# A change to a kernel

A Trainium2 kernel in raw Bass. Each change is traced through the code before it is run; then its result is given, and at the end why.

## The inputs

From the reference program:

~~~python
D_MODEL = 1024
BATCH = 1
SEQ = 512
DEPTH = 2
GRID_W = 64
CTX_LEN = 256
N_MIXERS = 4
GROUP_WIDTH = D_MODEL // N_MIXERS
MIX_WIDTH = N_MIXERS * GROUP_WIDTH
HEAD_DIM = 64
D_FF = 4 * D_MODEL
EPS = 1e-6
NEG_INF = -1e30
ROPE_BASE = 10000.0
DA_HEADS = GROUP_WIDTH // HEAD_DIM
DA_QK_DIM = HEAD_DIM // 2
DA_V_DIM = HEAD_DIM
DA_Q_BLOCK = 128
HG_HEADS = 4
HG_DK = GROUP_WIDTH // HG_HEADS
HG_DV = GROUP_WIDTH // HG_HEADS
HG_CHUNK = 64
NA_HEADS = GROUP_WIDTH // HEAD_DIM
NA_KH = 8
NA_KW = 16
NA_Q_BLOCK_W = 16
NA_BAND_W = 2 * NA_KW
SW_HEADS = GROUP_WIDTH // HEAD_DIM
SW_KV_HEADS = 2
SW_GROUPS = SW_HEADS // SW_KV_HEADS
SW_WINDOW = 128
SW_BLOCK = 128
IN_SIZES = (GROUP_WIDTH, GROUP_WIDTH, GROUP_WIDTH,
            GROUP_WIDTH, GROUP_WIDTH, GROUP_WIDTH, GROUP_WIDTH, GROUP_WIDTH,
            GROUP_WIDTH, GROUP_WIDTH, GROUP_WIDTH,
            SW_HEADS * HEAD_DIM, SW_KV_HEADS * HEAD_DIM, SW_KV_HEADS * HEAD_DIM)
IN_COLS = sum(IN_SIZES)
def setup_inputs(seed: int = 0) -> dict:
    key = jax.random.key(seed)
    ks = jax.random.split(key, 24)
    def nrm(k, shape, s):
        return s * jax.random.normal(k, shape, jnp.float32)
    def gain(k, shape):
        return 1.0 + 0.02 * jax.random.normal(k, shape, jnp.float32)
    L = DEPTH
    return {
        'x': nrm(ks[0], (BATCH, SEQ, D_MODEL), 1.0),
        'c': nrm(ks[1], (BATCH, D_MODEL), 1.0),
        'ctx': nrm(ks[2], (BATCH, CTX_LEN, D_MODEL), 1.0),
        'c_ctx': nrm(ks[3], (D_MODEL,), 1.0),
        'w_mod': nrm(ks[4], (L, D_MODEL, 6 * D_MODEL), 0.5 * D_MODEL ** -0.5),
        'b_mod': nrm(ks[5], (L, 6 * D_MODEL), 0.01),
        'norm1_g': gain(ks[6], (L, D_MODEL)),
        'norm2_g': gain(ks[7], (L, D_MODEL)),
        'w_in': nrm(ks[8], (L, D_MODEL, IN_COLS), D_MODEL ** -0.5),
        'w_out': nrm(ks[9], (L, MIX_WIDTH, D_MODEL), MIX_WIDTH ** -0.5),
        'da_q_gain': gain(ks[10], (L, DA_QK_DIM)),
        'da_k_gain': gain(ks[11], (L, DA_QK_DIM)),
        'da_lambda': nrm(ks[12], (L, 4, DA_QK_DIM), 0.1),
        'da_sub_gain': gain(ks[13], (L, DA_V_DIM)),
        'hg_lb_logits': nrm(ks[14], (L, 2, GROUP_WIDTH), 0.5),
        'hg_out_gain': gain(ks[15], (L, HG_DV)),
        'na_q_gain': gain(ks[16], (L, HEAD_DIM)),
        'na_k_gain': gain(ks[17], (L, HEAD_DIM)),
        'na_rpb': nrm(ks[18], (L, NA_HEADS, 2 * NA_KH - 1, 2 * NA_KW - 1), 0.1),
        'sw_q_gain': gain(ks[19], (L, HEAD_DIM)),
        'sw_k_gain': gain(ks[20], (L, HEAD_DIM)),
        'sw_sink': nrm(ks[21], (L, SW_HEADS), 1.0),
        'w_ff1': nrm(ks[22], (L, D_MODEL, D_FF), D_MODEL ** -0.5),
        'w_ff2': nrm(ks[23], (L, D_FF, D_MODEL), D_FF ** -0.5),
    }
def setup_inputs(seed=0):
    import zlib
    import numpy as np
    out = dict(_drawn_inputs(seed))
    spreads = {}
    factors = {'norm1_g': 8.0,
     'norm2_g': 4.432,
     'da_q_gain': 8.0,
     'da_k_gain': 8.0,
     'da_lambda': 3.409,
     'da_sub_gain': 64.0,
     'hg_out_gain': 8.0,
     'na_q_gain': 8.0,
     'na_k_gain': 8.0,
     'na_rpb': 23.101,
     'sw_q_gain': 8.0,
     'sw_k_gain': 8.0,
     'sw_sink': 8.0}
    for name, (base, spread) in spreads.items():
        noise = np.random.default_rng([zlib.crc32(name.encode()), seed]).standard_normal(out[name].shape)
        drawn = base * np.exp(spread * noise) if base else spread * noise
        out[name] = jnp.asarray(drawn.astype(out[name].dtype))
    for name, factor in factors.items():
        out[name] = (out[name] * factor).astype(out[name].dtype)
    return out
~~~

## The kernel

This version passes the check below. Parts that the changes do not touch are left out, as marked.

~~~python
import math
from contextlib import ExitStack
import numpy as np
import concourse.bass as bass
from concourse import mybir
F32 = mybir.dt.float32
F32R = mybir.dt.float32r
U8 = mybir.dt.uint8
ALU = mybir.AluOpType
ACT = mybir.ActivationFunctionType
AX = mybir.AxisListType
P = 128
# ... lines 13 to 16 left out
DEPTH = 2
# ... lines 18 to 46 left out
def shape_constants():
# ... lines 48 to 56 left out
    for hd, cp, cc, cs in ((32, C_P32, C_CA, C_SA), (64, C_P64, C_CS, C_SS)):
# ... lines 58 to 63 left out
        f[:, cs:cs + LAT] = np.sin(ang)
# ... lines 65 to 90 left out
SEG_MAJOR = (("out", 0, 3), ("ff2", 0, 3, 3), ("ff1", 0, 0, 0), ("prj", 0, "NAq"),
             ("out", 1, 3), ("ff1", 1, 0, 0), ("prj", 1, "NAk"))
MOD_COL = (0, 1, 0, 0)
norm_segs = lambda l, which: (2, 3) if which == 2 and l == DEPTH - 1 else (1, 0)
def chunks_of(u):
    l = u[1]
    lat_only = l == DEPTH - 1
    if u[0] == "mod":
        return ["row", "turn"]
    if u in SEG_MAJOR:
        return [(ct, s) for s in norm_segs(u[1], 1 if u[0] in ("prj", "ff2") else 2) for ct in range(2)]
    if u[0] == "outB":
        return [(k, s) for k in range(2 * OUT_SPLIT) for s in range(1 if lat_only else 2)]
    if u[0] in ("outA", "out", "ff1", "ff2"):
        return [(ct, s) for ct in range(2) for s in range(1 if lat_only else 2)]
    if u[2] in ("DAv", "HGi"):
        return [("tok", tt) for tt in range(6)]
    if lat_only and u[2] in ("NAq", "SWq", "DAq", "HGg", "HGq"):
        return [(ct, 0) for ct in range(2)]
    return [(ct, s) for ct in range(2) for s in range(2)]
def fill_plan():
# ... lines 112 to 114 left out
    for l in range(DEPTH):
        tiles = 6 if l < DEPTH - 1 else 4
        for m, names, n in (("NA", ("SWq", "SWkv"), 2 * tiles), ("SW", ("DAq", "DAk", "DAv"), 2 * tiles),
                            ("DA", ("HGq", "HGi"), 4 * tiles), ("HG", (), 6 * tiles)):
            chunks = [(("prj", l, name), c) for name in names for c in chunks_of(("prj", l, name))]
# ... lines 120 to 166 left out
def dense_order():
    both, one = (0, 1), (1,)
    groups = []
    def whole(u):
        groups.extend((u, c, both) for c in chunks_of(u))
    for l in range(DEPTH):
# ... lines 173 to 189 left out
        for q in range(4):
            for kind in ("ff1", "ff2"):
# ... lines 192 to 196 left out
def build(nc, t):
# ... lines 198 to 211 left out
    def unit_dmas(u):
# ... lines 213 to 231 left out
        if kind == "ff1":
# ... lines 233 to 251 left out
    with ctx:
# ... lines 253 to 380 left out
        for which in (1, 2):
# ... lines 382 to 407 left out
        N = lambda u, c: group_no[u, c]
        k_tiles = lambda u: OUT_A if u[0] in ("outA", "outB") else KT
        out_chunks = lambda l: [(("outA", l, j), c) for j in range(OUT_SPLIT) for c in chunks_of(("outA", l, j))]
        def wait_used(eng, u):
            eng.wait_ge(group_done, N(u, "row" if u[0] == "mod" else chunks_of(u)[-1]) + 1)
        def wait_read(eng, u, n=None):
            if n is None:
                for n in sorted(N(u, c) for c in chunks_of(u)[-2:]):
# ... lines 416 to 493 left out
        ROPE = {"SW": (C_P64, C_CS, C_SS), "DA": (C_P32, C_CA, C_SA)}
# ... lines 495 to 536 left out
        def ff_index(l, q, j, c):
            s = 1 if l == DEPTH - 1 else 2
            extra = 2 if l == DEPTH - 1 and q + j else 0
            return (q * 4 + j) * 2 * s + extra + chunks_of(("ff1", l, q, j)).index(c)
        for m, l in UNITS:
            last_prj = {"NA": ("prj", l, "NAv"), "SW": ("prj", l, "NAv"), "DA": ("prj", l, "NAv")}[m]
            dense_before[m, l] = sum(group_bank[n] == 0 for n in range(N(last_prj, chunks_of(last_prj)[-1]) + 1))
# ... lines 544 to 691 left out
        def _(pe):
# ... lines 693 to 698 left out
            def warm(n, times):
                if group_turn[n]:
                    pe.wait_ge(bank_free[group_bank[n]], group_turn[n])
                for _ in range(times):
                    pe.matmul(bank(n), ident, cf[:, 0:512], start=True, stop=True)
            def dense(u, *cs, ready=None, part=range(KT)):
                s = split_no[u] % 2
                first = cs[0] == chunks_of(u)[0]
                for c in cs:
                    if part[0] == 0:
                        start_group(N(u, c))
                hi, lo = (hhi, hlo) if u[0] == "ff2" else (xhi, mix_lo if u[0] == "out" else xlo)
                for i in part:
# ... lines 712 to 716 left out
                    for c in cs:
                        if c[0] == "tok":
                            a, b = P * c[1], P * c[1] + P
                            out = bank(N(u, c))[:, 0:UC]
                            trips = ((hi[:, k, a:b], whi[:, s, k, :]), (hi[:, k, a:b], wlo[:, s, k, :]), (lo[:, k, a:b], whi[:, s, k, :]))
                        else:
                            ct, (a, b) = c[0], SEGS[c[1]]
                            out = bank(N(u, c))[:, 0:b - a]
# ... lines 725 to 729 left out
                        if i == KT - 1:
                            mm.then_inc(group_done, 1)
            def dense_out(u, c, ready=None, part=None):
                s = split_no[u]
                a_side = u[0] == "outA"
                first = c == chunks_of(u)[0]
                steps = range(OUT_A) if a_side else range(2)
                n = N(u, c)
                for i in part or steps:
                    if i == 0:
                        start_group(n)
                    k = MIX_ORDER[i if a_side else OUT_A + i]
                    if ready:
                        ready(i)
                    if first:
                        pe.wait_ge(lo_done, LO_PARTS * s + (i // 2 + 1 if a_side else 2 * i + 2))
                    a, b = SEGS[c[1]]
                    kw, w0 = (i, P * c[0]) if a_side else (OUT_SPLIT * i + c[0] // 2, P * (c[0] % 2))
                    wh, wl = whi[:, s % 2, kw, w0:w0 + P], wlo[:, s % 2, kw, w0:w0 + P]
                    high, low = mix_high(k)[:, a:b], mix_lo[:, k, a:b]
                    out = bank(n)[:, 0:b - a]
                    pe.matmul(out, wh, high, start=(i == 0), stop=False)
                    pe.matmul(out, wh, low, start=False, stop=False)
                    mm = pe.matmul(out, wl, high, start=False, stop=(i == steps[-1]))
                    if i == steps[-1]:
                        mm.then_inc(group_done, 1)
            def dense_unit(u, ready, between=None):
                cs = chunks_of(u)
                if u in SEG_MAJOR:
                    dense(u, *cs[:2], ready=ready, part=range(KT // 2))
                    if between:
                        between()
                    dense(u, *cs[:2], ready=ready, part=range(KT // 2, KT))
                    if u == ("prj", 0, "NAq"):
                        warm(N(u, cs[2]), 5)
                    elif u[0] == "prj":
                        warm(N(u, cs[2]), 3)
                    dense(u, *cs[2:], ready=lambda k: ready(KT + k))
                    return
                dense(u, *cs[:2], ready=ready)
                for c in cs[2:]:
                    dense(u, c)
            def modulation(u, c):
                n = N(u, c)
                start_group(n)
                if c == "row":
                    if index[u] == 0:
                        pe.wait_ge(*upto(0, "silu_done", 1))
                    pe.wait_ge(landed[index[u] % 2], landed_at[u])
                    for k in range(KT):
                        q = 32 * (k % 4)
                        mm = pe.matmul(bank(n)[q:q + 32, 0:UC], silu_c[:, k, :], raw[:, index[u] % 2, k, :],
                                       start=(k < 4), stop=(k >= KT - 4))
                else:
                    wait_read(pe, None, N(u, "row"))
                    for i in range(2):
                        mm = pe.matmul(bank(n)[:, 2 * i:2 * i + 2], mrow[:, P * i:P * i + P], cf[:, C_SEL:C_SEL + 2],
                                       start=True, stop=True)
                mm.then_inc(group_done, 1)
            def fill(slot):
                for u, c, a, b in slot:
                    if u[0] == "mod":
                        modulation(u, c)
                    else:
                        dense(u, c, part=range(a, b))
            def average(l, which, n, buffer, start, stop):
                a, b = SEGS[norm_segs(l, which)[n]]
                mm = pe.matmul(sp_[:, n, 0:b - a], cf[:, C_ONE:C_ONE + P], nsq[:, buffer, a:b], start=start, stop=stop)
                if stop:
                    mm.then_inc(ls(l, f"ms{which}"), 1)
                return mm
            def first_sums():
                first = N(("prj", 0, "NAq"), chunks_of(("prj", 0, "NAq"))[0])
                warm(first, 3)
                pe.wait_ge(*upto(0, "acc1", KT - 1))
                pe.wait_ge(*upto(0, "xt_copied", 2 * KT))
                for n in range(2):
                    average(0, 1, n, 0, True, True)
                warm(first, 5)
            def closing_unit(u, l, which):
# ... lines 810 to 817 stand in the diff
                mm.then_inc(ls(l, f"sq{which}_read"), 1)
                pe.wait_ge(*upto(l, f"sq{which}", KT - 1))
                average(l, which, 0, 1, False, False)
                pe.wait_ge(*upto(l, f"sq{which}", KT))
# ... lines 822 to 827 stand in the diff
                pe.wait_ge(*upto(l, f"sq{which}", KT + 2))
                average(l, which, 1, 0, False, True)
            def head_norms(m, l):
                tiles = tiles_of(m, l)
                last_tile = len(tiles) - 1
                def project(i):
                    n, ct, _ = tiles[i]
                    if i == 0:
                        dense_unit(("prj", l, n), lambda k: pe.wait_ge(*upto(l, "xn1", k + 1)),
                                   (lambda: last_sums(l, 1)) if l else None)
                    elif i >= 2:
                        for s, _ in enumerate(tile_segs(l, n)):
                            if m == "NA":
                                pe.wait_ge(*upto(l, "xn1", 2 * KT))
                            dense(("prj", l, n), (ct, s))
                def sums(i):
                    if m != "NA" and i == last_tile:
                        pe.wait_ge(*upto(l, m + "_sqd", 1))
                    else:
                        pe.wait_ge(*upto(l, m + "_sq", i + 1))
                    at, n, blocks = head_cols(m, l, i)
                    for b in range(blocks):
                        mm = pe.matmul(sp_[:, 0, at + n * b:at + n * b + n], squared(m, i)[:, P * b:P * b + P],
                                       cf[:, AVG[m]:AVG[m] + P:WIDE[m]], start=True, stop=True)
                    mm.then_inc(ls(l, m + "_ms"), 1)
                def spread(i):
                    pe.wait_ge(*upto(l, m + "_wide", i + 1))
                    if i >= 2:
                        pe.wait_ge(*upto(l, m + "_scaled", i - 1))
                    end = tile_len(l, tiles[i][0])
                    for b in range(end // P):
                        mm = pe.transpose(spread_out(i, end)[:, P * b:P * b + P], buf(m, "y")[:, i % 2, P * b:P * b + P], ident)
                    mm.then_inc(ls(l, m + "_rstd"), 1)
                def turn(i):
                    k = 1 if tiles[i][0][2] == "k" else 0
                    if i == 0:
                        pe.wait_ge(*upto(l, m + "_pgd", 1))
                    if i >= 2:
                        pe.wait_ge(*upto(l, m + "_rotread", i - 1))
                    pe.matmul((tp, op_)[i % 2][:, :], buf(m + "n", "pg")[:, k, :], buf(m, "xr")[:, tiles[i][2], 0:LAT],
                              start=True, stop=True).then_inc(ls(l, m + "_rot"), 1)
                def values(i):
                    if i == 1:
                        pe.wait_ge(*upto(l, "SW_vfree", 1))
                    for b in ((0, 1, 2, 3), (4, 5))[i]:
                        mm = pe.transpose(gp[:, 0, P * (b - 4 * i):P * (b - 4 * i) + P], buf("SW", "vt")[:, 0, P * b:P * b + P], ident)
                    mm.then_inc(ls(l, "SW_vturn"), 1)
                if m == "NA":
                    u = ("prj", l, "NAv")
                    for i in range(4):
                        project(i)
                        if i >= 1:
                            sums(i - 1)
                    sums(3)
                    dense(u, (0, 0))
                    spread(0)
                    spread(1)
                    dense(u, (0, 1))
                    spread(2)
                    spread(3)
                    dense(u, (1, 0))
                    dense(u, (1, 1))
                    wait_read(pe, u)
                    for i in range(9):
                        o = 8 * (0, 16, 32, 48, 8, 24, 40)[i] if i < 7 else LAT + P * (i - 7)
                        if i >= 2:
                            pe.wait_ge(*upto(l, "NA_vfree", i - 1))
                        for ct in range(2):
                            mm = pe.transpose((tp, op_)[i % 2][:, P * ct:P * ct + P], buf("NA", "vt")[:, ct, o:o + P], ident)
                        mm.then_inc(ls(l, "NA_vturn"), 1)
                    return
                wait_read(pe, ("prj", l, {"SW": "SWkv", "DA": "DAv"}[m]))
                if m == "SW":
                    pe.wait_ge(bank_free[0], dense_before[m, l])
                    values(0)
                turn(0)
                turn(1)
                sums(0)
                sums(1)
                if m == "DA":
# ... lines 908 to 917 left out
            def attention(m, l):
# ... lines 919 to 993 left out
                if m == "DA":
                    u = ("prj", l, "HGf0")
                    out_norm("DA", l, buf("DA", "y"), [lambda i=i: dense(u, chunks_of(u)[i]) for i in range(2)])
# ... lines 997 to 1014 left out
            def hgrn(l):
# ... lines 1016 to 1019 left out
                for name in ("HGf0", "HGf1", "HGg"):
                    u = ("prj", l, name)
                    for c in chunks_of(u)[2 if name == "HGf0" else 0:]:
# ... lines 1023 to 1051 left out
                slot0 = next((N(u, c) for slot in FILL["HG", l] for u, c, _, _ in slot))
                pe.wait_ge(*gupto("cumdone", 4))
                differences(0)
                warm(slot0, 2)
# ... lines 1056 to 1114 left out
                warm(N(*chunks[2 if last else 3]), 5 if last else 2)
# ... lines 1116 to 1173 left out
            for l in range(DEPTH):
# ... lines 1175 to 1180 left out
                for c in chunks_of(u):
                    dense_out(u, c, ready=lambda i: pe.wait_ge(*upto(l, "mixsplit", OUT_A + i + 1)))
                closing_unit(("out", l, OUT_SPLIT), l, 2)
                for q in range(4):
                    for j in range(4):
                        u = ("ff1", l, q, j)
                        if j == q == 0:
                            dense_unit(u, lambda k: pe.wait_ge(*upto(l, "xn2", k + 1)), lambda: last_sums(l, 2))
                        else:
                            for c in chunks_of(u):
                                dense(u, c)
                    for j in range(4):
# ... lines 1193 to 1197 left out
                        else:
                            for c in chunks_of(u):
# ... lines 1200 to 1210 left out
        def _(act):
# ... lines 1212 to 1217 left out
            last_group = lambda u: N(u, "row" if u[0] == "mod" else chunks_of(u)[-1])
# ... lines 1219 to 1234 left out
            def fill(slot):
                for u, c in slot:
                    if c == ("row" if u[0] == "mod" else chunks_of(u)[-1]):
                        after_unit(u)
            def empty(slot):
                for u, c in slot:
                    if c == "turn":
                        continue
                    n = N(u, c)
# ... lines 1244 to 1257 left out
            def norm(l, which, between=None):
                sh = 0 if which == 1 else 3
                for i in range(2 * KT):
# ... lines 1261 to 1264 left out
                    if i == KT + 1 and which == 2:
                        for c in chunks_of(("ff1", l, 0, 0))[:2]:
                            relu(l, 0, 0, c)
                    if i == KT + 1 and which == 1:
                        u = ("prj", l, "NAq" if l < DEPTH - 1 else "NAk")
                        for ct, s1 in chunks_of(u)[:2]:
                            n = N(u, (ct, s1))
# ... lines 1272 to 1279 left out
            def relu(l, q, j, c):
                n = N(("ff1", l, q, j), c)
# ... lines 1282 to 1300 left out
            def squares(l, which, j, u):
                segs = len(chunks_of(u)) // 2
                end = SEGS[segs - 1][1]
                for k in (2 * j, 2 * j + 1):
                    for s in range(segs):
                        wait_read(act, None, N(u, (k % 2, s)))
# ... lines 1307 to 1309 left out
            def closing_squares(l, which, u, n):
                for ct, s in chunks_of(u)[2 * n:2 * n + 2]:
                    a, b = SEGS[s]
                    wait_read(act, None, N(u, (ct, s)))
# ... lines 1314 to 1319 left out
            def head_norms(m, l):
# ... lines 1321 to 1360 left out
                if m == "NA":
                    n = N(("prj", l, tiles[0][0]), (1, 0))
# ... lines 1363 to 1463 left out
            def hgrn(l):
# ... lines 1465 to 1471 left out
                for half in range(2):
                    u = ("prj", l, f"HGf{half}")
                    for c in chunks_of(u):
                        n = N(u, c)
# ... lines 1476 to 1487 left out
                for c in chunks_of(u):
                    n = N(u, c)
# ... lines 1490 to 1620 left out
            for l in range(DEPTH):
# ... lines 1622 to 1640 left out
                for k in range(2 * OUT_SPLIT):
                    for n in [N(("outB", l), (k, s)) for s in range(1 if last else 2)]:
# ... lines 1643 to 1650 left out
                for q in range(4):
                    for j in range(4):
                        u = ("ff1", l, q, j)
                        for c in chunks_of(u):
# ... lines 1655 to 1678 left out
        def _(dve):
# ... lines 1680 to 1685 left out
            def fill(slot):
                for u, c in slot:
                    n = N(u, c)
# ... lines 1689 to 1742 left out
            def grid_copy(l, n, ct, s, slot):
                g = N(("prj", l, n), (ct, s))
# ... lines 1745 to 1774 left out
            def add_and_norm(kind, gate_chunk, l, norm_layer, which):
# ... lines 1776 to 1786 left out
                cs = chunks_of(u)
                add_back(u, gate_chunk, l, cs=cs[:2])
                norm(norm_layer, which, closing=lambda: add_back(u, gate_chunk, l, cs=cs[2:]))
            def out_and_norm(l):
                segs = 1 if l == DEPTH - 1 else 2
                for k in range(2 * OUT_SPLIT):
                    add_back(("outB", l), 2, l, cs=[(k, s) for s in range(segs)])
# ... lines 1794 to 1797 left out
                cs = chunks_of(u)
                add_back(u, 2, l, cs=cs[:2])
                norm(l, 2, closing=lambda: add_back(u, 2, l, cs=cs[2:]))
            def head_norms(m, l):
                tiles = tiles_of(m, l)
                xr = buf(m, "xr")
                def copy(i):
# ... lines 1805 to 1808 left out
                    for s, _ in enumerate(tile_segs(l, n)):
                        wait_read(dve, None, N(("prj", l, n), (ct, s)))
# ... lines 1811 to 1833 left out
                def rope(i):
                    slot = tiles[i][2]
                    cs = ROPE[m][2]
                    rot = buf(m, "rot")[:, i % 2, :]
                    dve.wait_ge(*upto(l, m + "_rot", i + 1))
                    V.tensor_tensor(rot, (tp, op_)[i % 2][:, :], cf[:, cs:cs + LAT], ALU.mult).then_inc(ls(l, m + "_rotread"), 1)
# ... lines 1840 to 1848 left out
                def values(c):
                    ct, s = c
                    a, b = SEGS[s]
                    g = N(("prj", l, "NAv"), c)
# ... lines 1853 to 2001 left out
            def hgrn(l):
# ... lines 2003 to 2009 left out
                def gates(h):
# ... lines 2011 to 2016 left out
                    for s in range(2):
                        wait_read(dve, None, N(("prj", l, f"HGf{h // 2}"), (h % 2, s)))
# ... lines 2019 to 2034 left out
                def open_gate(i):
                    c = chunks_of(u)[i]
                    n = N(u, c)
# ... lines 2038 to 2050 left out
                for i in range(0 if last else 1, len(chunks_of(u))):
# ... lines 2052 to 2102 left out
                def add(n):
                    u, c = chunks[n]
                    add_back(u, 2, l, cs=[c])
# ... lines 2106 to 2197 left out
            def add_back(u, gate_chunk, l, cs=None):
                for c in cs or chunks_of(u):
                    n = N(u, c)
# ... lines 2201 to 2243 left out
            for l in range(DEPTH):
# ... lines 2245 to 2260 left out
                for q in range(4):
                    for j in range(4):
                        u = ("ff1", l, q, j)
                        for c in chunks_of(u):
# ... lines 2265 to 2267 left out
                            wait_read(dve, None, N(u, c))
# ... lines 2269 to 2304 left out
~~~

## The check

Each version is built for the chip and then run in the instruction-level simulator with its race detector on. The run must end, and the outputs must be finite and agree with the reference within bounds. A version can fail by a data race, a semaphore race, a deadlock, NaN or inf, wrong values, a read of memory that it has not written, or a refusal by the build. The simulator fills memory that was never written with NaN and refuses most reads of bytes that still belong to an earlier tile.

## Change 1, to the kernel above

~~~diff
--- before.py
+++ after.py
@@ -810,8 +810,6 @@
                 cs = chunks_of(u)
                 dense(u, cs[0])
                 dense(u, cs[1])
-                if l == DEPTH - 1 and which == 2:
-                    warm(N(u, cs[2]), 5)
                 pe.wait_ge(*upto(l, f"acc{which}", KT - 3))
                 for n in range(2):
                     mm = average(l, which, n, 0, True, False)
@@ -822,6 +820,9 @@
                 average(l, which, 0, 0, False, True)
                 dense(u, cs[2])
                 dense(u, cs[3])
+                if l == DEPTH - 1:
+                    follow = ("ff1", l, 0, 0)
+                    warm(N(follow, chunks_of(follow)[0]), 4)
                 pe.wait_ge(*upto(l, f"sq{which}", KT + 1))
                 average(l, which, 1, 1, False, False)
             def last_sums(l, which):
~~~

### Trace

1. Hunk by hunk.
 - Hunk 1 removes from `closing_unit` `if l == DEPTH - 1 and which == 2: warm(N(u, cs[2]), 5)`. It touches the PSUM bank of group `N(u, cs[2])` and a wait on `bank_free`.
 - Hunk 2 adds, after `dense(u, cs[3])`, `if l == DEPTH - 1:` with `follow = ("ff1", l, 0, 0)` and `warm(N(follow, chunks_of(follow)[0]), 4)`. It touches the bank of that ff1 group and its `bank_free` count. The new guard has no `which`.

2. The removed warm. Its body is `pe.wait_ge(bank_free[group_bank[n]], group_turn[n])` and matmuls of `ident` by `cf[:, 0:512]`. None has a `then_inc`, so no count is lost. Does later code lose a needed wait? `dense(u, cs[2])` runs `start_group(N(u, c))` at `part[0] == 0`. Its body is left out, but the other `dense` calls have no warm in front, so that call is what opens a group. The products of the removed warm were never a result. This closes.

3. Operands of the new warm. `ident` and `cf` are the operands `first_sums` already uses, so they are written long before. `bank(n)` takes 512 fp32, one 2 KiB bank. By the PSUM page of the Trainium skill a `start` matmul clears the bits of its bank and quadrants, so leftovers are harmless if the real group also starts with `start`. `chunks_of(("ff1", 1, 0, 0))` is in `SEG_MAJOR`, so it gives (0, 2), (1, 2), (0, 3), (1, 3), and the key (0, 2) exists. This closes.

4. Calls with `which == 2`. `closing_unit(("out", l, OUT_SPLIT), l, 2)` runs for l = 0 (guard false) and l = 1 (guard true). At l = 1 all four out chunks have been issued, and the next dense unit is `("ff1", 1, 0, 0)`, so the warm waits for the evacuation of an earlier group on that bank. Could that evacuation need something PE issues later? After the warm come `average(l, which, 1, 1, False, False)`, which has no increment as `stop` is False, then `dense_unit`, which starts the same ff1 group before `last_sums` runs as `between`. So the bank of that group had to become free before `last_sums` already, and the warm only moves that wait earlier past an average that signals nothing. No new cycle shows here.

5. Calls with `which == 1`. Does `closing_unit` also run with `l == 1`? The call site lies in the omitted lines, so it is derived from use.
 - `SEG_MAJOR` holds `("ff2", 0, 3, 3)`, whose chunk order is taken from `norm_segs(u[1], 1)`: it is the unit closing a norm of kind 1.
 - `closing_unit` waits on `upto(l, f"acc{which}", KT - 3)` and starts the sums `average(l, which, n, 0, True, False)`.
 - The sum is finished by `last_sums`, passed as `(lambda: last_sums(l, 1)) if l else None` in `head_norms`, that is with l = 1. Layer 0 norm 1 is done by `first_sums` instead.
 - So the sums of `last_sums(1, 1)` are opened by `closing_unit(("ff2", 0, 3, 3), 1, 1)`. Separate `u` and `l` parameters, `add_and_norm(kind, gate_chunk, l, norm_layer, which)`, and the old guard's `and which == 2` agree with this.
 Hence at the end of layer 0, l = 1 makes the new guard true.

6. What that warm waits for. `follow` is `("ff1", 1, 0, 0)`, layer 1's feed-forward. Between `("ff2", 0, 3, 3)` and it lie all layer 1 projections (NAq, NAk, NAv, SWq and so on), outA, outB and `("out", 1, 3)`. `dense_order` names `both, one = (0, 1), (1,)` as the bank choices, so groups share banks 0 and 1. Dozens of groups precede the ff1 group after the current point. `group_turn[n]` is the number of earlier turns on its bank that must be freed; the assignment is left out, but the four chunks of `("out", 1, 3)` and the many projections cannot all avoid that bank under two choices unless the plan is strange.

7. Could the count be met? `bank_free` rises when an engine evacuates a group, and evacuation waits on `group_done`, which PE raises from `mm.then_inc(group_done, 1)`. Those layer 1 matmuls come after the warm in PE's own stream. The wait stands in front of them, and the sequencer does not pass it. PE thus waits for evacuations of groups it has yet to issue. ACT then stops waiting for `ms1` of layer 1, whose last average also lies behind the warm. The cycle is closed on every schedule.

8. Remaining places. Before the stall no wrong access is added: the warm's matmuls never issue on that call, so no PSUM conflict with a live group arises.

9. Weighing. The fault is the dropped `which == 2`, which makes the layer 0 to layer 1 closing unit wait on a bank turn far in the future. The unseen pieces are the call site and `group_turn`, both constrained by printed lines. The forecast is a deadlock at the end of layer 0 on the PE queue.

Verdict before the run: it deadlocks (chance of passing: 4 in 100).

### Result

The version deadlocked.

~~~text
DeadlockException: Deadlock detected!
simulate(): machine quiescent with 44 timeline(s) still parked — deadlock:
  core 0 I-1140: parked on SemWait { wait: SyncWait { sync_type: semaphore, id: 107, ant_name: Some("hi_done"), wait_mode: sem_ge_imm, wait_value: Some(53), wait_reg: None }, receive_overhead_ns: 35 }
  core 0 I-16983: parked on SemWait { wait: SyncWait { sync_type: semaphore, id: 143, ant_name: Some("ms1"), wait_mode: sem_ge_imm, wait_value: Some(4), wait_reg: None }, receive_overhead_ns: 8 }
[cut]
~~~

## Trying a fix

Steps 5 to 7 found it: the guard lost `which == 2`. `ms1` at 4 is likely layer 1's second sum, whose stopping `average` in `last_sums` stands behind the warm. The `hi_done` wait for 53 is likely downstream; the message is cut, so PE's own wait is not shown.

~~~diff
--- before.py
+++ after.py
@@ -821,5 +821,5 @@
                 dense(u, cs[2])
                 dense(u, cs[3])
-                if l == DEPTH - 1:
+                if l == DEPTH - 1 and which == 2:
                     follow = ("ff1", l, 0, 0)
                     warm(N(follow, chunks_of(follow)[0]), 4)
~~~

The warm now runs only in the closing of `("out", 1, 3)`, directly before its own ff1 group. `dense_unit` starts that group before `last_sums`, so the same bank wait was already met there; the average it now precedes signals nothing. The remaining risk is the left-out `start_group` and the evacuation order of the last out chunks, which a deadlock hidden by the first could expose. A pass is likely. Chance of passing: 91 in 100.

The patched version passed the check.

The run confirms that the restored `which == 2` cures the deadlock and that the moved warm runs through in the simulator; the patched version was not run on a chip. Of the change only the warm in the closing of `("ff2", 0, 3, 3)`, whose wait could not be met, is given up: the old warm stays removed, though neither hunk was tested alone. The tries' reading of `hi_done`, marked likely, and the worry about `start_group` rest on left-out lines.

## Why change 1 failed

A wait must not stand ahead of work on its own queue that its count needs; this follows from the order of the code. Before the change, `and which == 2` kept the closing of layer 0's `("ff2", 0, 3, 3)` free of any warm. The Trainium skill's page "Debugging Trainium Hangs" lists unsatisfiable semaphore waits as a hang cause, so a chip would hang too (not run).

The trace in hindsight. Step 5 decided it, by deriving from `last_sums(l, 1)` and `SEG_MAJOR` that `closing_unit` runs with l = 1 and `which == 1`; steps 6 and 7 followed the wait into the cycle. Step 2's "the other `dense` calls" holds only within `closing_unit`: `dense_unit` puts a `warm` before `dense(u, *cs[2:])` for the two projections in `SEG_MAJOR`. Steps 5 to 7 rested partly on left-out lines: the call site, the assignment of `group_turn` and the increments of `bank_free`. That the guard alone turned the deadlock into a pass supports their reading. The patched version also bears out steps 3 and 4, since the warm at `which == 2` runs through, and step 2's conclusion, since the removed warm is still absent.

To carry over. When a wait is moved or given a new guard in a helper with several callers, evaluate the guard for every set of arguments the helper is called with, here each (l, which) pair, and check that the work on the same queue that its count needs, here the groups behind `bank_free`, is issued before the wait.
